# A change to a kernel

A Trainium2 kernel in Tile. Each change is traced through the code before it is run; then its result is given, and at the end why.

## The inputs

From the reference program:

~~~python
D_MODEL = 1024
BATCH = 1
SEQ = 1024
DEPTH = 1
D_MIX = D_MODEL
D_CONV = D_MIX // 2
CONV_GROUPS = 8
CONV_GROUP_DIM = D_CONV // CONV_GROUPS
CONV_WIDTH = 3
GDN_HEADS = 4
GDN_HEAD_DIM = (D_MIX - D_CONV) // GDN_HEADS
GDN_WIDTH = GDN_HEADS * GDN_HEAD_DIM
GDN_CONV_WIDTH = 4
GDN_CHUNK = 64
D_FF = 2816
NORM_EPS = 1e-6
D_IN_PROJ = 3 * D_CONV + 4 * GDN_WIDTH + 2 * GDN_HEADS
kernel_name = 'hybrid_conv_gdn_macaron'
_drawn_inputs = setup_inputs
def setup_inputs(seed: int = 0) -> dict:
    key = jax.random.key(seed)
    ks = jax.random.split(key, 20)
    nrm = lambda k_, shape, fan_in: jax.random.normal(k_, shape, jnp.float32) * (fan_in ** -0.5)
    gain = lambda k_, shape: 1.0 + 0.05 * jax.random.normal(k_, shape, jnp.float32)
    L = DEPTH
    return {
        'x': jax.random.normal(ks[0], (BATCH, SEQ, D_MODEL), jnp.float32),
        'ffn1_norm': gain(ks[1], (L, D_MODEL)),
        'ffn1_w_in': nrm(ks[2], (L, D_MODEL, 2 * D_FF), D_MODEL),
        'ffn1_w_out': nrm(ks[3], (L, D_FF, D_MODEL), D_FF),
        'mix_norm': gain(ks[4], (L, D_MODEL)),
        'w_mix_in': nrm(ks[5], (L, D_MODEL, D_IN_PROJ), D_MODEL),
        'conv_short_w': nrm(ks[6], (L, CONV_WIDTH, D_CONV), CONV_WIDTH),
        'conv_out_norm': gain(ks[7], (L, D_CONV)),
        'gdn_conv_w': nrm(ks[8], (L, GDN_CONV_WIDTH, 3 * GDN_WIDTH), GDN_CONV_WIDTH),
        'gdn_A_log': jnp.log(jax.random.uniform(ks[9], (L, GDN_HEADS), jnp.float32, 1.0, 16.0)),
        'gdn_dt_bias': 1.0 + 0.1 * jax.random.normal(ks[10], (L, GDN_HEADS), jnp.float32),
        'gdn_out_norm': gain(ks[11], (L, GDN_HEAD_DIM)),
        'w_mix_out': nrm(ks[12], (L, D_MIX, D_MODEL), D_MIX),
        'ffn2_norm': gain(ks[13], (L, D_MODEL)),
        'ffn2_w_in': nrm(ks[14], (L, D_MODEL, 2 * D_FF), D_MODEL),
        'ffn2_w_out': nrm(ks[15], (L, D_FF, D_MODEL), D_FF),
        'final_norm': gain(ks[16], (D_MODEL,)),
    }
def setup_inputs(seed=0):
    import zlib
    import numpy as np
    out = dict(_drawn_inputs(seed))
    spreads = {}
    factors = {'gdn_A_log': 3.363, 'gdn_dt_bias': 8.0, 'gdn_out_norm': 3.82, 'ffn2_norm': 3.404}
    for name, (base, spread) in spreads.items():
        noise = np.random.default_rng([zlib.crc32(name.encode()), seed]).standard_normal(out[name].shape)
        drawn = base * np.exp(spread * noise) if base else spread * noise
        out[name] = __import__('jax').numpy.asarray(drawn.astype(out[name].dtype))
    for name, factor in factors.items():
        out[name] = (out[name] * factor).astype(out[name].dtype)
    return out
~~~

## The kernel

This version passes the check below. Parts that the changes do not touch are left out, as marked.

~~~python
from contextlib import ExitStack
import concourse.bass as bass
import concourse.tile as tile
from concourse import mybir
from concourse._compat import with_exitstack
F32 = mybir.dt.float32
F32R = mybir.dt.float32r
AF = mybir.ActivationFunctionType
ALU = mybir.AluOpType
P = 128
D = 1024
T = 1024
KT = D // P
KH = KT // 2
HALF = 512
NH = T // HALF
# ... lines 17 to 19 left out
HEADS = 4
C = 128
NCH = T // C
CPH = NCH // NH
EPS = 1e-6
SLOTS = 56
RAWS = 8
WBUFS = 7
TEMPS = 16
AHEAD_PREP, AHEAD_LOAD = 4, 9
# ... lines 30 to 35 stand in the diff
C_M1 = C_IDB + BLK
C_MB = C_M1 + BLK
C_IND = C_MB + BLK * len(LEVELS)
C_PN = C_IND + 2
C_PP = C_PN + 8
NCONST = C_PP + 8
# ... lines 42 to 50 left out
def tile_hybrid(
    ctx: ExitStack,
    tc: tile.TileContext,
    xT: bass.AP,
    w1_in: bass.AP,
# ... lines 56 to 58 left out
    w_z: bass.AP,
    w_cv: bass.AP,
    w_mo: bass.AP,
    w2_in: bass.AP,
# ... lines 63 to 66 left out
):
    nc = tc.nc
    PS = bass.MemoryType.PSUM
    const = ctx.enter_context(tc.tile_pool(name="const", bufs=1))
    dram = ctx.enter_context(tc.tile_pool(name="dram", bufs=1, space=bass.MemoryType.DRAM))
    wp = ctx.enter_context(tc.tile_pool(name="wp", bufs=1))
    xp = ctx.enter_context(tc.tile_pool(name="xp", bufs=1))
    def slot(dt, name):
        return xp.tile([P, HALF], dt, name=name, tag="s", bufs=SLOTS)
    def raw_tile(name="raw"):
        return wp.tile([P, HALF], F32, name=name, tag="raw", bufs=RAWS)
    def tt_tile(name):
        return wp.tile([P, HALF], F32, name=name, tag="tt", bufs=4)
    def load(src):
        raw = raw_tile()
        tc.keep_in_program_order(nc.sync.dma_start(out=raw, in_=src))
        return raw
    def split(src, alloc, names=("hi", "lo")):
        hi = alloc(F32R, names[0])
        lo = alloc(F32R, names[1])
        tc.keep_in_program_order(nc.scalar.copy(out=hi, in_=src))
        nc.vector.tensor_tensor(out=lo, in0=src, in1=hi.bitcast(F32), op=ALU.subtract)
        return hi, lo
    def wsplit(src):
# ... lines 91 to 106 stand in the diff
        return scope["ps"].tile([P, 512], F32, name=f"ps_{tag}", tag=tag, bufs=bufs)
    def temp(dt, name):
        return temp4(dt, name)[:, 0:HALF]
    def temp4(dt, name):
        return scope["sb"].tile([P, HALF + 4], dt, name=name, tag="t", bufs=scope["temps"])
    vs = const.tile([P, NVEC], F32, name="vs")
    nc.sync.dma_start(out=vs, in_=vec)
    cs = const.tile([P, NCONST], F32, name="cs")
    early = const.tile([P, 1], F32, name="early")
    nc.vector.memset(early, 0.0)
    nc.scalar.activation(out=early, in_=early, func=AF.Square)
# ... lines 118 to 135 left out
    count, queue = [0], []
    def later(n, f):
        queue.append((count[0] + n, f))
    def tick():
        count[0] += 1
        due = [f for n, f in queue if n <= count[0]]
        queue[:] = [e for e in queue if e[0] > count[0]]
        for f in due:
            f()
# ... lines 145 to 153 left out
    class Norm:
        def __init__(self, hh, bank="ps"):
            self.hh, self.acc, self.rb, self.bank, self.waiting = hh, None, None, bank, []
        def square(self, d, eng=None):
            sq = temp(F32, "sq" if self.acc is not None else "nacc")
            nc.scalar.activation(out=sq, in_=self.hh[d], func=AF.Square)
            if self.acc is not None:
                (eng or nc.gpsimd).tensor_tensor(out=self.acc, in0=self.acc, in1=sq, op=ALU.add)
            else:
                self.acc = sq
        def reduce(self):
            cp = psum(self.bank)
            for b in range(4):
                tc.keep_in_program_order(
# ... lines 168 to 170 left out
            nc.vector.tensor_scalar(out=ms, in0=cp[:, 0:4], scalar1=1.0 / D, scalar2=EPS,
                                    op0=ALU.mult, op1=ALU.add)
            self.rs = const.tile([P, 4], F32, name="rs", tag="rs", bufs=4)
            nc.gpsimd.tensor_tensor(out=self.rs, in0=ms, in1=pneg[:, 0:4], op=ALU.pow)
        def spread(self):
            ps = psum(self.bank)
            for b in range(4):
                tc.keep_in_program_order(
                    nc.tensor.matmul(out=ps[:, b * P:(b + 1) * P], lhsT=self.rs[:, b:b + 1].broadcast_to([P, P]),
                                     rhs=ident, start=True, stop=True))
            self.rb = const.tile([P, HALF], F32, name="rb", tag="rb", bufs=2)
            nc.scalar.copy(out=self.rb, in_=ps)
            for f in self.waiting:
                f()
        def after(self, n, m):
            later(n, self.reduce)
            later(n + m, self.spread)
        def then(self, f):
            if self.rb is None:
                self.waiting.append(f)
            else:
                f()
# ... lines 193 to 199 stand in the diff
            hd_ = self.h[0][d]
            xh = slot(F32R, "xh")
            xl = slot(F32R, "xl")
            nc.scalar.activation(out=xh, in_=hd_, func=AF.Copy, scale=self.gain(d))
# ... lines 204 to 238 stand in the diff
                b["S4"][k] = split(s4, slot)
    class Pair:
        def __init__(self, x, norms, srcs, dest, done):
            self.x, self.norms, self.srcs, self.dest, self.done = x, norms, srcs, dest, done
            self.early, self.r, self.t, self.w = False, {}, {}, {}
        def get(self, *names):
            for n in names:
                row, col_ = int(n[1]) - 1, int(n[2]) - 1
                self.r[n] = load(self.srcs[col_][:, row * HALF:(row + 1) * HALF])
        def ready(self, n, src=None):
            self.w[n] = wsplit(self.r[n] if src is None else src)
        def tsum(self, n, p, q, op):
            self.t[n] = tt_tile(n)
            pool_tt(self.t[n], p, q, op)
            self.ready(n, self.t[n])
        def head1(self, first=None):
            self.early = True
            def run():
# ... lines 257 to 263 stand in the diff
                 lambda: self.ready("B21"), lambda: self.get("B21"))
        def body(self):
            r, t = self.r, self.t
            def blocks(n):
                return self.x.b[n]
            def run_p1():
                self.x_ps = psum()
                prod(self.x_ps, self.w.pop("B11"), blocks("A11"), True)
                self.p1 = temp(F32, "p1")
                nc.vector.tensor_tensor(out=self.p1, in0=self.x_ps, in1=self.norms[0].rb, op=ALU.mult)
            def prep_p6():
                t["T1"] = tt_tile("T1")
# ... lines 276 to 283 stand in the diff
                nc.vector.tensor_tensor(out=self.u2, in0=self.y, in1=self.p1, op=ALU.add)
            def run_p5():
                self.z = psum()
                prod(self.z, self.w.pop("T1"), blocks("S1"), True)
            def run_p7():
                prod(self.y, self.w.pop("T3"), blocks("S3"), False)
                u3 = temp(F32, "u3")
                nc.vector.tensor_tensor(out=u3, in0=self.y, in1=self.p1, op=ALU.add)
                nc.vector.tensor_tensor(out=self.dest("C22"), in0=self.z, in1=u3, op=ALU.add)
                self.done("C22")
            def run_p2():
                if not self.early:
                    prod(self.x_ps, self.w.pop("B21"), blocks("A12"), False)
                nc.vector.tensor_tensor(out=self.dest("C11"), in0=self.x_ps, in1=self.norms[0].rb, op=ALU.mult)
                self.done("C11")
            def run_p4():
                prod(self.y, self.w.pop("T4"), blocks("A22"), False)
                nc.vector.tensor_tensor(out=self.dest("C21"), in0=self.y, in1=self.p1, op=ALU.add)
                self.done("C21")
            def run_p3():
                prod(self.z, self.w.pop("B22"), blocks("S4"), False)
                nc.vector.tensor_tensor(out=self.dest("C12"), in0=self.z, in1=self.u2, op=ALU.add)
                self.done("C12")
            early = self.early
            if not early:
                task(run_p1, lambda: self.ready("B11"), lambda: self.get("B11"))
            task(run_p6, prep_p6, lambda: self.get(*["B11"] * early, "B12", "B22"))
            task(run_p5, lambda: self.ready("T1", t["T1"]))
            task(run_p7, lambda: self.tsum("T3", r["B22"], r["B12"], ALU.subtract))
            task(run_p2, None if early else lambda: self.ready("B21"), lambda: self.get("B21"))
            task(run_p4, lambda: self.tsum("T4", r["B21"], t["T2"], ALU.add))
            task(run_p3, lambda: self.ready("B22"))
    def gate_pair(x, norms, w_in, j, gs, store):
        t = {}
        def dest(n):
            t[n] = temp(F32, "g" + n)
            return t[n]
        def done(n):
            if n in ("C11", "C21"):
                nc.scalar.activation(out=t[n], in_=t[n], func=AF.Silu)
            other = {"C11": "C12", "C12": "C11", "C21": "C22", "C22": "C21"}[n]
            if other in t:
                hf = 0 if n in ("C11", "C12") else 1
                g = t["C12"] if hf == 0 else t["C22"]
                nc.vector.tensor_tensor(out=g, in0=g, in1=t["C21" if hf else "C11"], op=ALU.mult)
                gs[j, hf] = g
# ... lines 330 to 336 stand in the diff
            nc.sync.dma_start(out=g_dr[n][k], in_=g)
        def store(j, hf):
            k = j // 2
            if hf == 0:
                put("A11" if j % 2 == 0 else "A12", k, gs[j, 0])
            elif j % 2:
# ... lines 343 to 358 stand in the diff
        return g_dr
    def ffn_out(acc, g_dr, w_out, t1_done, t2_done):
        tsum = {}
        rows = {"B11": (0, 0), "B12": (0, 1), "B21": (1, 0), "B22": (1, 1)}
        def get(n, k):
            row, c = rows[n]
            return load(w_out[2 * k + row][:, c * HALF:(c + 1) * HALF])
        def step(banks, a, b, k, start):
            r, ops = {}, {}
            def loads():
                r["x"] = load(g_dr[a][k])
                for n in {"T1": (), "T3": (), "nT2": ("B11", "B12", "B22"), "T4": ("B21",)}.get(b, (b,)):
                    r[n] = get(n, k)
            def ready():
                if b == "nT2":
                    for n in ("T1", "nT2", "T3"):
                        tsum[n, k] = slot(F32, n)
                    pool_tt(tsum["T1", k], r["B12"], r["B11"], ALU.subtract)
                    pool_tt(tsum["nT2", k], tsum["T1", k], r["B22"], ALU.subtract)
                    pool_tt(tsum["T3", k], r["B22"], r["B12"], ALU.subtract)
                if b == "T4":
                    t = tsum[b, k] = tsum.pop(("nT2", k))
                    pool_tt(t, t, r["B21"], ALU.add)
                ops["x"] = split(r["x"], temp, ("ghi", "glo"))
                ops["w"] = wsplit(tsum[b, k] if b[0] != "B" else r[b])
            def run():
                x, w = ops["x"], ops["w"]
                if start and k == 0:
                    banks[:] = [psum() for _ in range(KH)]
                for d in range(KH):
# ... lines 389 to 391 left out
        def product(banks, a, b, start, *to, then=None, after=None):
            for k in range(NK):
                step(banks, a, b, k, start)
            def add():
# ... lines 396 to 402 left out
                if after is not None:
                    after()
            task(add)
# ... lines 406 to 408 left out
        product(ba, "nS2", "nT2", False, "C21")
        product(bb, "S4", "B22", True, "C12")
        product(ba, "S1", "T1", False, "C12", "C22", after=t1_done)
        product(bb, "S3", "T3", True, "C21", "C22", then=lambda d: t2_done(d + KH))
        product(ba, "A22", "T4", True, "C21", then=t2_done)
    def scoped(stack, name, temps=0):
        scope["sb"] = stack.enter_context(tc.tile_pool(name=name, bufs=1))
        scope["ps"] = stack.enter_context(tc.tile_pool(name=name + "ps", bufs=1, space=PS))
        scope["temps"] = temps
    def residual(src):
        tiles = [[None] * KT for _ in range(NH)]
        def fill():
            for hf in range(NH):
                for d in range(KT):
                    tiles[hf][d] = slot(F32, "h")
                    nc.sync.dma_start(out=tiles[hf][d], in_=src[hf][d])
        return tiles, fill
    h = [[slot(F32, "h") for d in range(KT)] for hf in range(NH)]
    h_dr = [[dram.tile([P, HALF], F32, name=f"h_dr{hf}{d}") for d in range(KT)] for hf in range(NH)]
    with ExitStack() as stack:
        scoped(stack, "f1", TEMPS)
        x = Blocks(h, "ffn1")
        norms = [Norm(h[hf]) for hf in range(NH)]
        firsts = []
        for d in range(KT):
            nc.sync.dma_start(out=h[0][d], in_=xT[0, d])
# ... lines 435 to 453 stand in the diff
        nm = [Norm(acc[hf]) for hf in range(NH)]
        def t1_done():
            for d in range(KT):
                xm.plain1(d)
# ... lines 458 to 466 stand in the diff
        nc.sync.dma_start(out=wba[:, 0:KT, :], in_=w_ba)
        nc.vector.tensor_tensor(out=wba[:, KT:12, :], in0=wba[:, KH:KT, :], in1=wba[:, 0:KH, :], op=ALU.subtract)
        wba2 = const.tile([P, 12, 16], F32R, name="wba2")
        nc.scalar.copy(out=wba2[:, :, 0:8], in_=wba)
        nc.vector.tensor_tensor(out=wba2[:, :, 8:16], in0=wba, in1=wba2[:, :, 0:8].bitcast(F32), op=ALU.subtract)
        ba = const.tile([P, NCH, 8], F32, name="ba")
        def project_ba(hf):
            pb = psum()
            parts = ([(0, "A11"), (KH, "A12")], [(0, "S1"), (KT, "A22")])[hf]
            steps = [(w0 + k, xm.b[n][k][i]) for w0, n in parts for k in range(KH) for i in range(2)]
            for n, (k, v) in enumerate(steps):
# ... lines 478 to 483 stand in the diff
                                    identity=ident[0:16, 0:16])
            ptv = pt[:, 0:16 * CPH].rearrange("p (c e) -> p c e", e=16)
            bl = const.tile([P, CPH, 8], F32, name="bl", tag="bl", bufs=1)
            nc.vector.tensor_copy(out=bl, in_=ptv[:, :, 8:16])
            bah = ba[:, hf * CPH:(hf + 1) * CPH, :]
            if hf == 0:
                nc.vector.tensor_tensor(out=bl, in0=ptv[:, :, 0:8], in1=bl, op=ALU.add)
# ... lines 491 to 496 stand in the diff
            return ap.rearrange("p (c e) -> p c e", e=HEADS)
        beta = small("beta")
        gcol = small("gcol")
        def gates():
            nc.scalar.activation(out=ch(beta), in_=ba[:, :, 0:4], func=AF.Exp, scale=-1.0)
            nc.vector.tensor_scalar(out=beta, in0=beta, scalar1=1.0, scalar2=None, op0=ALU.add)
            nc.vector.reciprocal(out=beta, in_=beta)
            ya = small("ya")
            nc.vector.tensor_tensor(out=ch(ya), in0=ba[:, :, 4:8],
                                    in1=vs[:, V_DT:V_DT + 4].unsqueeze(1).broadcast_to([P, NCH, HEADS]), op=ALU.add)
            ny = small("ny")
            nc.vector.tensor_scalar(out=ny, in0=ya, scalar1=-1.0, scalar2=None, op0=ALU.mult)
            nc.vector.tensor_tensor(out=ny, in0=ny, in1=ya, op=ALU.min)
            nc.scalar.activation(out=ny, in_=ny, func=AF.Exp)
            ealog = small("ealog", 4)
            nc.scalar.activation(out=ealog, in_=vs[:, V_AL:V_AL + 4], func=AF.Exp)
            ut = small("ut")
            nc.vector.tensor_scalar(out=ut, in0=ny, scalar1=2.0, scalar2=None, op0=ALU.add)
            nc.vector.reciprocal(out=ut, in_=ut)
            nc.vector.tensor_tensor(out=ut, in0=ut, in1=ny, op=ALU.mult)
            s2 = small("s2")
            nc.vector.tensor_tensor(out=s2, in0=ut, in1=ut, op=ALU.mult)
            poly = small("poly")
            nc.vector.tensor_scalar(out=poly, in0=s2, scalar1=1.0 / 15, scalar2=1.0 / 13, op0=ALU.mult, op1=ALU.add)
            for n in (11, 9, 7, 5, 3, 1):
                nc.vector.tensor_tensor(out=poly, in0=poly, in1=s2, op=ALU.mult)
                nc.vector.tensor_scalar(out=poly, in0=poly, scalar1=1.0 / n, scalar2=None, op0=ALU.add)
            nc.vector.tensor_tensor(out=poly, in0=poly, in1=ut, op=ALU.mult)
            nc.vector.tensor_scalar(out=ya, in0=ya, scalar1=0.0, scalar2=None, op0=ALU.max)
            nc.vector.scalar_tensor_tensor(out=gcol, in0=poly, scalar=2.0, in1=ya, op0=ALU.mult, op1=ALU.add)
            nc.vector.tensor_scalar(out=gcol, in0=gcol, scalar1=-1.0, scalar2=None, op0=ALU.mult)
            nc.vector.tensor_tensor(out=ch(gcol), in0=ch(gcol),
                                    in1=ealog.unsqueeze(1).broadcast_to([P, NCH, HEADS]), op=ALU.mult)
        qkv_dr = [[dram.tile([P, HEADS, HALF], F32, name=f"qkv_dr{g}{hf}") for hf in range(NH)] for g in range(3)]
        def conv4(n, hf, us):
# ... lines 532 to 534 left out
            else:
                nc.vector.tensor_copy(out=u[:, 0:3], in_=us[0][:, HALF:HALF + 3])
            acc = temp(F32, "cv")
            wc = V_GC + 4 * n
            nc.scalar.activation(out=acc, in_=u[:, 3:HALF + 3], func=AF.Copy, scale=vcol(wc + 3))
            for i in range(3):
                nc.vector.scalar_tensor_tensor(out=acc, in0=u[:, i:i + HALF], scalar=vcol(wc + i), in1=acc,
                                               op0=ALU.mult, op1=ALU.add)
            nc.scalar.activation(out=acc, in_=acc, func=AF.Silu)
            nc.sync.dma_start(out=qkv_dr[n // HEADS][hf][:, n % HEADS, :], in_=acc)
        def qkv_pair(n):
            us = {}
            def dest(name):
                us[name] = temp4(F32, "u")
                return us[name][:, 3:HALF + 3]
            def done(name):
                i = int(name[2]) - 1
                t1, t2 = (us.get(f"C{hf}{i + 1}") for hf in (1, 2))
                if name[1] == "1":
                    conv4(n + i, 0, [t1])
                    if t2 is not None:
                        conv4(n + i, 1, [t1, t2])
                elif t1 is not None:
# ... lines 558 to 577 stand in the diff
    with ExitStack() as stack:
        scoped(stack, "mx")
        mx = scope["sb"]
        rb1 = nm[0].rb
        a21 = []
        for k in range(KH):
            r = tt_tile("h21")
            nc.sync.dma_start(out=r, in_=h_dr[1][k])
            nc.vector.scalar_tensor_tensor(out=r, in0=r, scalar=xm.gain(k), in1=nm[1].rb, op0=ALU.mult, op1=ALU.mult)
            a21.append(split(r, slot))
        xs_all = [xm.b["A11"] + xm.b["A12"], a21 + xm.b["A22"]]
        ring = {n: [slot(F32R if n == "r0" else F32, n) for _ in range(b)]
# ... lines 590 to 592 left out
        def gt_tile(name, bufs=None):
# ... lines 594 to 599 left out
        def per_head(ps, lhs, rhs, start=True, stop=True):
            for t in range(HEADS):
                sl = slice(t * P, (t + 1) * P)
                nc.tensor.matmul(out=ps[:, sl], lhsT=lhs[:, sl], rhs=rhs[:, sl], start=start, stop=stop)
        def flip(src):
            ps = psum("aux")
            for t in range(HEADS):
                sl = slice(t * P, (t + 1) * P)
                nc.tensor.transpose(out=ps[:, sl], in_=src[:, sl], identity=ident)
            return ps
# ... lines 610 to 628 left out
        def small_tile(name, bufs=2):
# ... lines 630 to 641 left out
        def build(c):
# ... lines 643 to 695 left out
            at = dec
# ... lines 697 to 772 left out
        def scan(c):
            hf, ts = c // CPH, slice((c % CPH) * C, (c % CPH + 1) * C)
            kg, qg, v, kd, at, y, gl, bk2, qn, qn2 = chunk.pop(c)
# ... lines 776 to 820 left out
            for t in range(HEADS):
                sl = slice(t * P, (t + 1) * P)
                nc.scalar.activation(out=ot[:, sl], in_=po[:, sl], func=AF.Copy, scale=fac[:, t:t + 1])
# ... lines 824 to 827 left out
            for pr_ in range(2):
                nc.sync.dma_start(out=y_dr[1][hf][pr_][:, :, ts], in_=heads(yt)[:, 2 * pr_:2 * pr_ + 2, :])
            yield
        def conv_norm(acc, t, hf):
            sq = mx.tile([P, HALF], F32, name="sq", tag="cs", bufs=3)
            nc.scalar.activation(out=sq, in_=acc, func=AF.Square)
            def reduce():
                pc2 = psum("mm")
# ... lines 836 to 839 left out
                nc.vector.tensor_scalar(out=ms, in0=pc2[:, 0:8], scalar1=1.0 / 64, scalar2=EPS,
                                        op0=ALU.mult, op1=ALU.add)
                rs = mx.tile([P, 8], F32, name="crs", tag="crs", bufs=2)
                nc.gpsimd.tensor_tensor(out=rs, in0=ms, in1=pneg[:, 0:8], op=ALU.pow)
                later(6, lambda: scale(rs))
            def scale(rs):
                rw = mx.tile([P, HALF], F32, name="rw", tag="cs", bufs=3)
                nc.scalar.copy(out=rw.rearrange("p (e i) -> p e i", i=64), in_=along(rs, 64))
                rb = psum("mm")
                for b in range(4):
                    nc.tensor.matmul(out=rb[:, b * P:(b + 1) * P], lhsT=rw[:, b * P:(b + 1) * P],
                                     rhs=ident, start=True, stop=True)
                nc.vector.scalar_tensor_tensor(out=acc, in0=acc, scalar=vcol(V_CO + t), in1=rb,
# ... lines 853 to 868 stand in the diff
                    wk, ks = w[k // KH], slice(k % KH * P, (k % KH + 1) * P)
                    mm3(ps, wk[0][:, ks], wk[1][:, ks], *xs_all[hf][k], k == 0, k == KT - 1)
                    if k < KT - 1:
                        yield
                evac(hf, ps)
                yield
        def z_steps():
            for t in range(HEADS):
                def evac(hf, ps):
                    s = mx.tile([P, HALF], F32, name="s", tag="cs", bufs=3)
                    if hf == 0:
                        nc.vector.tensor_tensor(out=s, in0=ps, in1=rb1, op=ALU.mult)
                    nc.scalar.activation(out=s, in_=ps if hf else s, func=AF.Silu)
                    nc.sync.dma_start(out=z_dr[hf][:, t, :], in_=s)
                yield from unit_steps(evac)
            z_done.append(True)
        def conv_steps():
            rb2 = slot(F32, "rb2")
            nc.gpsimd.tensor_tensor(out=rb2, in0=rb1, in1=rb1, op=ALU.mult)
            for t in range(4):
                ccs, us, accs = [], [], []
                def evac_c(hf, ps):
                    cc = mx.tile([P, HALF], F32, name="cc", tag="cs", bufs=3)
                    if hf == 0:
                        nc.vector.tensor_tensor(out=cc, in0=ps, in1=rb2, op=ALU.mult)
                    else:
                        nc.scalar.copy(out=cc, in_=ps)
                    ccs.append(cc)
                def evac_h(hf, ps):
                    u = mx.tile([P, HALF + 4], F32, name="u", tag="halo", bufs=2)
                    if hf == 0:
                        nc.vector.memset(u[:, 0:2], 0.0)
                    else:
                        nc.vector.tensor_copy(out=u[:, 0:2], in_=us[0][:, HALF:HALF + 2])
                    nc.vector.tensor_tensor(out=u[:, 2:HALF + 2], in0=ps, in1=ccs[hf], op=ALU.mult)
                    us.append(u)
                    wc = V_CS + 3 * t
                    acc = mx.tile([P, HALF], F32, name="acc", tag="acc", bufs=3)
                    nc.scalar.activation(out=acc, in_=u[:, 2:HALF + 2], func=AF.Copy, scale=vcol(wc + 2))
                    for i in range(2):
                        nc.vector.scalar_tensor_tensor(out=acc, in0=u[:, i:i + HALF], scalar=vcol(wc + i), in1=acc,
                                                       op0=ALU.mult, op1=ALU.add)
                    if hf == 0:
                        nc.gpsimd.tensor_tensor(out=acc, in0=acc, in1=rb1, op=ALU.mult)
                    accs.append(acc)
                def evac_b(hf, ps):
                    nc.vector.tensor_tensor(out=accs[hf], in0=ps, in1=accs[hf], op=ALU.mult)
# ... lines 916 to 922 stand in the diff
        rest = others()
        owed = [0.0]
        def pump(n):
            owed[0] += n
            while owed[0] >= 1:
                owed[0] -= 1
                next(rest, None)
        def drive(main, side, n_main, n_side):
            more = side is not None
            for n, _ in enumerate(main):
                pump(n_main)
                if more and n % 2 == 1:
                    more = next(side, 0) is None
                    pump(n_side)
            if side is not None:
                for _ in side:
                    pump(n_side)
        drive(build(0), None, *PACE[0])
        for c in range(1, NCH):
# ... lines 942 to 952 stand in the diff
        norms2 = [Norm(h2[hf]) for hf in range(NH)]
# ... lines 954 to 973 stand in the diff
                    hn = h2[hf][d]
                    nc.vector.tensor_tensor(out=hn, in0=ps, in1=hn, op=ALU.add)
                    if part == 1:
                        if hf == 0:
# ... lines 978 to 991 stand in the diff
        def scale_out(hf):
            for d in range(KT):
                a = acc[hf][d]
                if d % 2 == 0:
                    nc.scalar.activation(out=a, in_=a, func=AF.Copy, scale=vcol(V_N["final"] + d))
                    nc.gpsimd.tensor_tensor(out=a, in0=a, in1=last[hf].rb, op=ALU.mult)
                else:
                    nc.vector.scalar_tensor_tensor(out=a, in0=a, scalar=vcol(V_N["final"] + d), in1=last[hf].rb,
                                                   op0=ALU.mult, op1=ALU.mult)
                (nc.scalar if hf and d % 2 else nc.sync).dma_start(out=out[hf, d], in_=a)
        def out_t1():
            for d in range(KT):
                last[0].square(d)
            last[0].after(30, 4)
            last[0].then(lambda: scale_out(0))
        ffn_out(acc, g_dr, w2_out, out_t1, lambda d: last[1].square(d, nc.vector))
        run_tasks()
# ... lines 1009 to 1011 left out
        while queue:
            tick()
def _constants(np):
# ... lines 1015 to 1018 left out
    for b in LEVELS:
        cols.append(np.where(((e // b) % 2 == 1) & (f // b == e // b - 1), -1.0, 0.0))
    cols.append(a[:, None] // 64 == np.arange(2)[None, :])
    cols.append(np.full((P, 8), -0.5))
    cols.append(np.where(np.arange(8) < HEADS, 0.5, -0.5)[None, :] + np.zeros((P, 8)))
    return np.concatenate([np.asarray(c, np.float32) for c in cols], axis=1)
def kernel(**inputs):
# ... lines 1026 to 1032 left out
    def w_in(w):
# ... lines 1034 to 1052 left out
        "w_z": col_tiles(wm[:, 3072:3584]),
        "w_cv": col_tiles(wm[:, 0:1536]),
# ... lines 1055 to 1062 left out
    args = [nc.dram_tensor(k, v.shape, mybir.dt.from_np(v.dtype), kind="ExternalInput").ap()
# ... lines 1064 to 1070 left out
~~~

## The check

Each version is built for the chip and then run in the instruction-level simulator with its race detector on. The run must end, and the outputs must be finite and agree with the reference within bounds. A version can fail by a data race, a semaphore race, a deadlock, NaN or inf, wrong values, a read of memory that it has not written, or a refusal by the build. The simulator fills memory that was never written with NaN and refuses most reads of bytes that still belong to an earlier tile. Tile gives a tile its slot at its first write; tiles of one tag take their slots in the order in which the code first writes them, while other ready work may be reordered; a deadlock over slots is found when the kernel is built.

## Change 1, to the kernel above

~~~diff
--- before.py
+++ after.py
@@ -30,6 +30,7 @@
 BLK = 32
 NB = C // BLK
 LEVELS = (2, 4, 8, 16)
+EARLY = 4
 PACE = ((3.5, 0.0), (2.1, 0.2))
 C_ID, C_LE, C_GT, C_ONE = 0, 128, 256, 384
 C_IDB = 512
@@ -91,16 +92,23 @@
         return split(src, lambda dt, name: wp.tile([P, HALF], dt, name=name, tag=name, bufs=WBUFS), ("whi", "wlo"))
     def pool_tt(out, in0, in1, op):
         tc.keep_in_program_order(nc.gpsimd.tensor_tensor(out=out, in0=in0, in1=in1, op=op))
-    tasks = []
+    tasks, done_to = [], [0, 0, 0]
     def task(run=None, prep=None, load=None):
         tasks.append((load, prep, run))
-    def run_tasks():
-        n = len(tasks)
-        for i in range(-AHEAD_LOAD, n):
-            for stage, at in ((0, i + AHEAD_LOAD), (1, i + AHEAD_PREP), (2, i)):
-                if 0 <= at < n and tasks[at][stage] is not None:
-                    tasks[at][stage]()
-        del tasks[:]
+    def run_tasks(to=None, between=None):
+        to = len(tasks) if to is None else to
+        while done_to[2] < to:
+            stage = 2
+            if done_to[1] < min(done_to[2] + AHEAD_PREP + 1, len(tasks)):
+                stage = 0 if done_to[0] < min(done_to[1] + AHEAD_LOAD - AHEAD_PREP + 1, len(tasks)) else 1
+            f = tasks[done_to[stage]][stage]
+            done_to[stage] += 1
+            if f is not None:
+                f()
+            if stage < 2:
+                continue
+            if between is not None:
+                between()
     scope = {}
     def psum(tag="ps"):
         bufs = {"ps": 8, "mm": 4, "aux": 4}[tag]
@@ -193,7 +201,7 @@
     class Blocks:
         def __init__(self, h, which):
             self.h, self.g = h, V_N[which]
-            self.b = {}
+            self.b, self.s1 = {}, []
         def gain(self, d):
             return vcol(self.g + d)
         def plain1(self, d):
@@ -204,35 +212,42 @@
             nc.vector.scalar_tensor_tensor(out=xl, in0=hd_, scalar=self.gain(d), in1=xh.bitcast(F32),
                                            op0=ALU.mult, op1=ALU.subtract)
             self.b.setdefault("A11" if d < KH else "A12", []).append((xh, xl))
-        def normed(self, hf, d, rb):
-            hd_ = self.h[hf][d]
-            nc.vector.scalar_tensor_tensor(out=hd_, in0=hd_, scalar=self.gain(d), in1=rb,
-                                           op0=ALU.mult, op1=ALU.mult)
+        def norm1(self, rb):
+            for d in range(KT):
+                hd_ = self.h[0][d]
+                nc.vector.scalar_tensor_tensor(out=hd_, in0=hd_, scalar=self.gain(d), in1=rb,
+                                               op0=ALU.mult, op1=ALU.mult)
+        def begin2(self, k):
+            h2 = self.h[1]
+            nc.scalar.activation(out=h2[k], in_=h2[k], func=AF.Copy, scale=self.gain(k))
+            s1 = temp(F32, "s1")
+            nc.vector.scalar_tensor_tensor(out=s1, in0=h2[k + KH], scalar=self.gain(k + KH), in1=h2[k],
+                                           op0=ALU.mult, op1=ALU.add)
+            self.s1.append(s1)
         def sums(self, norms):
-            h, b = self.h, self.b
-            for d in range(KT):
-                self.normed(0, d, norms[0].rb)
+            h, b, rb = self.h, self.b, norms[1].rb
             for n in ("S1", "nS2", "S3", "S4", "A22"):
                 b[n] = [None] * KH
-            s1s, s2s = [], []
+            s2s = []
             for k in range(KH):
-                self.normed(1, k, norms[1].rb)
-                self.normed(1, k + KH, norms[1].rb)
-                s1 = temp(F32, "s1")
-                pool_tt(s1, h[1][k], h[1][k + KH], ALU.add)
+                s1 = self.s1[k]
+                nc.vector.tensor_tensor(out=s1, in0=s1, in1=rb, op=ALU.mult)
                 s2 = temp(F32, "s2")
                 nc.vector.tensor_tensor(out=s2, in0=h[0][k], in1=s1, op=ALU.subtract)
                 b["nS2"][k] = split(s2, slot)
-                s1s.append(s1)
                 s2s.append(s2)
             for k in range(KH):
-                b["S1"][k] = split(s1s[k], slot)
+                b["S1"][k] = split(self.s1[k], slot)
+                pool_tt(h[1][k], h[1][k], rb, ALU.mult)
             for k in range(KH):
                 s3 = temp(F32, "s3")
                 pool_tt(s3, h[0][k], h[1][k], ALU.subtract)
                 b["S3"][k] = split(s3, slot)
             for k in range(KH):
-                b["A22"][k] = split(h[1][k + KH], slot)
+                x22 = h[1][k + KH]
+                nc.vector.scalar_tensor_tensor(out=x22, in0=x22, scalar=self.gain(k + KH), in1=rb,
+                                               op0=ALU.mult, op1=ALU.mult)
+                b["A22"][k] = split(x22, slot)
             for k in range(KH):
                 s4 = temp(F32, "s4")
                 pool_tt(s4, h[0][k + KH], s2s[k], ALU.add)
@@ -257,7 +272,12 @@
                 self.x_ps = psum()
                 prod(self.x_ps, self.w.pop("B11"), self.x.b["A11"], True)
                 self.p1 = temp(F32, "p1")
-                nc.scalar.copy(out=self.p1, in_=self.x_ps)
+                norm = self.norms[0]
+                if norm.rb is not None:
+                    nc.vector.tensor_tensor(out=self.p1, in0=self.x_ps, in1=norm.rb, op=ALU.mult)
+                else:
+                    nc.scalar.copy(out=self.p1, in_=self.x_ps)
+                    norm.then(lambda: pool_tt(self.p1, self.p1, norm.rb, ALU.mult))
             task(run, lambda: self.ready("B11", first), None if first is not None else lambda: self.get("B11"))
         def head2(self):
             task(lambda: prod(self.x_ps, self.w.pop("B21"), self.x.b["A12"], False),
@@ -276,8 +296,6 @@
                 pool_tt(t["T1"], r["B12"], r["B11"], ALU.subtract)
                 self.tsum("T2", t["T1"], r["B22"], ALU.subtract)
             def run_p6():
-                if self.early:
-                    pool_tt(self.p1, self.p1, self.norms[0].rb, ALU.mult)
                 self.y = psum()
                 prod(self.y, self.w.pop("T2"), blocks("nS2"), True)
                 self.u2 = temp(F32, "u2")
@@ -330,7 +348,7 @@
                 store(j, hf)
         return Pair(x, norms, (w_in[j, 0], w_in[j, 1]), dest, done)
     G_BLOCKS = ("A11", "A12", "A22", "S1", "nS2", "S3", "S4")
-    def ffn_in(x, norms, w_in, n_early, firsts=None, name="f"):
+    def ffn_in(x, norms, w_in, n_early, firsts=None, name="f", also={}):
         gs = {}
         g_dr = {n: [dram.tile([P, HALF], F32, name=f"{name}{n}{k}") for k in range(NK)] for n in G_BLOCKS}
         def put(n, k, g):
@@ -343,16 +361,27 @@
                 put("A22", k, gs[j, 1])
             if j % 2 and (j, 0) in gs and (j, 1) in gs:
                 a11, a12, a21, a22 = gs[j - 1, 0], gs[j, 0], gs[j - 1, 1], gs[j, 1]
-                s = {n: temp(F32, n) for n in ("S1", "nS2", "S3", "S4")}
-                for n, (p, q, op) in {"S1": (a21, a22, ALU.add), "nS2": (a11, s["S1"], ALU.subtract),
-                                      "S3": (a11, a21, ALU.subtract), "S4": (a12, s["nS2"], ALU.add)}.items():
-                    pool_tt(s[n], p, q, op)
+                s = {}
+                def make(n, p, q, op):
+                    s[n] = temp(F32, n)
+                    pool_tt(s[n], p, q if q is not None else s[{"nS2": "S1", "S4": "nS2"}[n]],
+                            op)
                     put(n, k, s[n])
+                for i, args in enumerate((("S1", a21, a22, ALU.add), ("nS2", a11, None, ALU.subtract),
+                                          ("S3", a11, a21, ALU.subtract), ("S4", a12, None, ALU.add))):
+                    later(8 + 5 * i, lambda args=args: make(*args))
         pairs = [gate_pair(x, norms, w_in, j, gs, store) for j in range(NJ)]
+        n = 0
         for i, p in enumerate(pairs[:n_early]):
             p.head1(firsts[i] if firsts and i < len(firsts) else None)
+            if n in also:
+                task(prep=also[n])
+            n += 1
         for p in pairs[:n_early]:
             p.head2()
+            if n in also:
+                task(prep=also[n])
+            n += 1
         task(lambda: x.sums(norms))
         for p in pairs:
             p.body()
@@ -435,19 +464,25 @@
             if d % 2 == 0:
                 firsts.append(load(w1_in[d // 2, 0][:, 0:HALF]))
         nc.sync.dma_start(out=cs, in_=cst)
-        for d in range(KT):
-            nc.sync.dma_start(out=h[1][d], in_=xT[1, d])
-        for d in range(KT):
-            x.plain1(d)
-        for d in range(KT):
-            norms[0].square(d, nc.vector)
-        norms[0].after(16, 4)
-        def second():
+        def t1_rest():
             for d in range(KT):
-                norms[1].square(d, nc.vector)
-        later(20, second)
-        norms[1].after(25, 4)
-        g_dr = ffn_in(x, norms, w1_in, 4, firsts, name="f1")
+                norms[0].square(d, nc.vector)
+            norms[0].after(24, 4)
+            norms[0].then(lambda: x.norm1(norms[0].rb))
+        def t2_load():
+            for k in range(KH):
+                for d in (k, k + KH):
+                    nc.sync.dma_start(out=h[1][d], in_=xT[1, d])
+        def t2_start():
+            for k in range(KH):
+                for d in (k, k + KH):
+                    norms[1].square(d, nc.vector)
+                x.begin2(k)
+            norms[1].after(20, 4)
+        task(prep=lambda: x.plain1(0))
+        g_dr = ffn_in(x, norms, w1_in, 6, firsts, name="f1",
+                      also={0: lambda: [x.plain1(d) for d in range(1, 4)], 2: lambda: [x.plain1(d) for d in range(4, 8)],
+                            4: t1_rest, 5: t2_load, 7: t2_start})
         acc, fill = residual([[xT[hf, d] for d in range(KT)] for hf in range(NH)])
         task(fill)
         xm = Blocks(acc, "mix")
@@ -458,9 +493,12 @@
                 nm[0].square(d)
                 nc.sync.dma_start(out=h_dr[0][d], in_=acc[0][d])
             nm[0].after(30, 4)
+            nm[0].then(lambda: xm.norm1(nm[0].rb))
         def t2_done(d):
             nm[1].square(d)
             nc.sync.dma_start(out=h_dr[1][d], in_=acc[1][d])
+            if d < KH:
+                xm.begin2(d)
         ffn_out(acc, g_dr, w1_out, t1_done, t2_done)
         task(lambda: nm[1].after(6, 4))
         wba = const.tile([P, 12, 8], F32, name="wba")
@@ -478,6 +516,8 @@
                 nc.tensor.matmul(out=pb[0:16, :], lhsT=wba2[:, k, :], rhs=v, start=(n == 0), stop=(n == len(steps) - 1))
             bas = temp(F32, "bas")
             nc.scalar.copy(out=bas[0:16], in_=pb[0:16, :])
+            later(10, lambda: finish_ba(hf, bas))
+        def finish_ba(hf, bas):
             pt = psum()
             for c in range(CPH):
                 nc.tensor.transpose(out=pt[:, c * 16:(c + 1) * 16], in_=bas[0:16, c * C:(c + 1) * C],
@@ -491,6 +531,7 @@
                 nc.vector.tensor_tensor(out=bah, in0=bl, in1=along(nm[0].rs, 8), op=ALU.mult)
             else:
                 nc.vector.tensor_tensor(out=bah, in0=ptv[:, :, 0:8], in1=bl, op=ALU.add)
+                gates()
         def small(name, n=NCH * HEADS):
             return const.tile([P, n], F32, name=name, tag=name)
         def ch(ap):
@@ -558,20 +599,30 @@
                     conv4(n + i, 1, [t1, t2])
             return Pair(xm, nm, (w_qkv[n], w_qkv[n + 1]), dest, done)
         pairs = [qkv_pair(n) for n in (4, 6, 0, 2, 8, 10)]
-        for p in pairs[:3]:
+        for p in pairs[:EARLY]:
             p.head1()
-        for p in pairs[:3]:
+        for p in pairs[:EARLY]:
             p.head2()
         task(lambda: xm.sums(nm))
-        def with_ba():
-            project_ba(0)
-            project_ba(1)
-            gates()
         for i, p in enumerate(pairs):
             p.body()
-            if i == 0:
-                task(with_ba)
-        run_tasks()
+            if i == 1:
+                task(lambda: project_ba(0))
+            if i == 2:
+                task(lambda: project_ba(1))
+        order = [w_z[t] for t in range(HEADS)] + [w_cv[i * 4 + t] for t in range(4) for i in (1, 2, 0)]
+        loaded, ahead = [], []
+        def load_unit():
+            if order:
+                src = order.pop(0)
+                loaded.append([load(src[:, i * HALF:(i + 1) * HALF]) for i in range(2)])
+        def get_unit():
+            if loaded:
+                ahead.append([wsplit(r) for r in loaded.pop(0)])
+        n_qkv = len(tasks)
+        task(None, get_unit, load_unit)
+        task(None, None, load_unit)
+        run_tasks(n_qkv)
     z_dr = [dram.tile([P, HEADS, HALF], F32, name=f"z_dr{hf}") for hf in range(NH)]
     y_dr = [[[dram.tile([P, 2, HALF], F32, name=f"y_dr{part}{hf}{pr}") for pr in range(2)]
              for hf in range(NH)] for part in range(2)]
@@ -853,16 +904,11 @@
                                                op0=ALU.mult, op1=ALU.mult)
                 nc.sync.dma_start(out=y_dr[0][hf][t // 2][:, t % 2, :], in_=acc)
             later(4, reduce)
-        order = [w_z[t] for t in range(HEADS)] + [w_cv[i * 4 + t] for t in range(4) for i in (1, 2, 0)]
-        ahead, z_done = [], []
-        def get_unit():
-            src = order.pop(0)
-            raws = [load(src[:, i * HALF:(i + 1) * HALF]) for i in range(2)]
-            ahead.append([wsplit(r) for r in raws])
+        z_done = []
         def unit_steps(evac):
             w = ahead.pop(0)
-            if order:
-                get_unit()
+            load_unit()
+            get_unit()
             for hf in range(NH):
                 ps = psum("mm")
                 for k in range(KT):
@@ -916,7 +962,6 @@
                     conv_norm(accs[hf], t, hf)
                 for evac in (evac_c, evac_h, evac_b):
                     yield from unit_steps(evac)
-        get_unit()
         def others():
             yield from z_steps()
             yield from conv_steps()
@@ -942,11 +987,6 @@
             drive(build(c), scan(c - 1), *PACE[1])
         for _ in rest:
             pass
-        drive(scan(NCH - 1), None, 0, 0)
-        while queue:
-            tick()
-    with ExitStack() as stack:
-        scoped(stack, "f2", TEMPS)
         h2 = [[None] * KT for _ in range(NH)]
         h2_dr = [[dram.tile([P, HALF], F32, name=f"h2_dr{hf}{d}") for d in range(KT)] for hf in range(NH)]
         x2 = Blocks(h2, "ffn2")
@@ -954,20 +994,23 @@
         def mix_out(part, hf):
             ys, ws, w = [], [], {}
             def loads(u):
-                if u == 0:
+                if u == 0 and part == 0:
                     ys[:] = [load(y_dr[part][hf][k // 2][:, k % 2, :]) for k in range(4)]
                 w[u] = [load(w_mo[part, u][:, i * HALF:(i + 1) * HALF]) for i in range(2)]
             def ready(u):
                 if u == 0:
+                    if part == 1:
+                        ys[:] = [load(y_dr[part][hf][k // 2][:, k % 2, :]) for k in range(4)]
                     ys[:] = [split(y, slot) for y in ys]
                 w[u] = [wsplit(r) for r in w[u]]
+                if part == 0:
+                    for d in (2 * u, 2 * u + 1):
+                        h2[hf][d] = slot(F32, "h2")
+                        tc.keep_in_program_order(nc.scalar.dma_start(out=h2[hf][d], in_=h_dr[hf][d]))
             def run(u):
                 for dd in range(2):
                     d = 2 * u + dd
-                    if part == 0:
-                        hn = h2[hf][d] = slot(F32, "h2")
-                        nc.sync.dma_start(out=hn, in_=h_dr[hf][d])
-                    ps = psum()
+                    ps = psum("ps" if part else "mm")
                     for k in range(4):
                         wk, sl = w[u][k // 2], slice((k % 2 * 2 + dd) * P, (k % 2 * 2 + dd + 1) * P)
                         mm3(ps, wk[0][:, sl], wk[1][:, sl], *ys[k], k == 0, k == 3)
@@ -978,14 +1021,33 @@
                             x2.plain1(d)
                         norms2[hf].square(d)
                         nc.sync.dma_start(out=h2_dr[hf][d], in_=hn)
+                        if hf == 1 and d >= KH:
+                            x2.begin2(d - KH)
             for u in range(4):
                 task(lambda u=u: run(u), lambda u=u: ready(u), lambda u=u: loads(u))
             if part == 1:
                 task(lambda: norms2[hf].after(6, 4))
-        for part in range(2):
-            for hf in range(NH):
-                mix_out(part, hf)
-        g_dr = ffn_in(x2, norms2, w2_in, 3, name="f2")
+                if hf == 0:
+                    norms2[0].then(lambda: x2.norm1(norms2[0].rb))
+        run_tasks()
+        final_scan = scan(NCH - 1)
+        for n in range(12):
+            tick()
+            if n % 4 == 3:
+                next(final_scan)
+        mix_out(0, 0)
+        mix_out(0, 1)
+        n_mix = len(tasks)
+        mix_out(1, 0)
+        mix_out(1, 1)
+        run_tasks(n_mix, lambda: next(final_scan, None))
+        for _ in final_scan:
+            pass
+        while queue:
+            tick()
+    with ExitStack() as stack:
+        scoped(stack, "f2", TEMPS)
+        g_dr = ffn_in(x2, norms2, w2_in, EARLY, name="f2")
         acc, fill = residual(h2_dr)
         task(fill)
         last = [Norm(acc[hf]) for hf in range(NH)]
~~~

### Trace

1. The hunks in order.
- `EARLY = 4` is a new constant.
- `run_tasks` becomes resumable. `done_to` counts loads, preps and runs, `to` bounds the runs, and `between` is called after each run.
- `Blocks` gains `norm1` and `begin2`, and `sums` now reads `self.s1`, which takes temps of tag "t".
- `head1` multiplies `p1` by `rb` itself or through `norm.then`, and `run_p6` loses that multiply.
- `store` delays its sums with `later`. `ffn_in` takes `also`.
- The f1 prologue becomes prep tasks. `nm[0].then`, `xm.begin2` and `finish_ba` are added, and `gates` moves.
- The unit weight loads move before "mx" as `load_unit`/`get_unit`.
- `mix_out` moves partly into "mx". Part 0 uses bank "mm", part 1 loads `ys` in `ready`, and `h2` loads go on the ACT queue.

2. The new task loop against the old one. Before run i, preps go up to `done_to[2] + AHEAD_PREP + 1` = i+5, so through index i+4. Before prep p, loads go up to `done_to[1] + 6`, so through index p+5. The old loop at i had loads through i+9 and preps through i+4, which is the same distance. Lists end at `len(tasks)`. A task's load always precedes its own prep, which closes the loop by itself.

3. Resumption. `run_tasks(n_qkv)` sees n_qkv+2 tasks. Before run n_qkv-1 the preps reach n_qkv+2, so both `load_unit` calls and one `get_unit` have run. `loaded` then holds unit 1 and `ahead` holds unit 0. The first `unit_steps` pops unit 0, loads unit 2 and splits unit 1. The last trip finds `order` and `loaded` empty, and both functions guard that. The unit indexing is consistent.

4. Does `p1` get its factor exactly once? With `rb` set, the DVE multiplies from PSUM. With `rb` unset, ACT copies and `norm.then` appends one Pool multiply on SBUF operands. `spread` calls the waiting functions after it writes `rb`. `p1` is SBUF in both cases, so Pool never touches PSUM, as the Trainium skill on PSUM requires. Each path multiplies once.

5. Algebra of `begin2` and `sums`. `begin2` leaves h[1][k] = g·h and s1 = g·h[k+4] + g·h[k]. `sums` multiplies s1 by `rb`, h[1][k] by `rb`, and x22 by gain and `rb`. These are the old values. `self.s1` must have four entries: `t2_start` gives k = 0..3, `t2_done(d)` for d < KH gives four after both half-2 tiles (the product before the last runs d+KH first), and the mix gives d-KH = 0..3. `square` of h[1][k] precedes the scaling in each caller. The values agree.

6. Does any `temp` run while scope "mx" has `temps` 0? `begin2` and `square` for the second FFN are in `run(u)` of part 1, which lies beyond n_mix, so they run under "f2". Part 0 preps use `slot` and `wsplit` from xp and wp, and part 0 runs use "mm", which exists in "mx". The scope suits each call.

7. Is `y_dr[1]` read before `scan(NCH-1)` is issued? Number the mix tasks 0..3 (part 0, hf 0), 4..7 (part 0, hf 1), 8..11 (part 1, hf 0), 12 (norm), 13..16 (part 1, hf 1), 17 (norm). `run_tasks(n_mix)` with n_mix at 8 preps through 11. The `ready` of task 8 reads `y_dr[1][0]`, written by chunks 0..3, which were issued long before. Task 13 is prepped before run 9, after the scan is drained. The DRAM order holds.

8. The move changes the order of the raw ring, which has `RAWS = 8`. The `load` calls, in code order:
- For p = 8, loads through p+5 = 13 precede prep 8.
- Part 1 loads issue only `w[u]`, two raws each: task 8 → W8a, W8b; 9 → two; 10 → two; 11 → two; 12 has no load; 13 → two.
- Raws of tasks 0..7 are already split, since preps 0..7 come earlier.
- At the start of `ready(0)` for task 8, ten unsplit raws have been written in code order: eight fill the ring and W13a, W13b wait.

9. Next, `ready(0)` runs `ys[:] = [load(y_dr[part][hf][k // 2][:, k % 2, :]) for k in range(4)]`. That is four more tiles of tag "raw", behind W13a and W13b. Then `ys[:] = [split(y, slot) for y in ys]`, and only after it `w[u] = [wsplit(r) for r in w[u]]`.

10. Can a slot come free for `ys`? The eight holders are W8..W11. A raw is released after its `split` readers: `tc.keep_in_program_order(nc.scalar.copy(out=hi, in_=src))` and the DVE subtract, which reads `hi`. The first candidate is W8a. Its ACT copy is kept in program order after the four ACT copies of `ys`. Those need the `ys` DMAs, which need raw slots, and two slots must first go to W13a and W13b. The chain is: `ys` copy ← `ys` load ← free raw slot ← W8 copy ← `ys` copy. That is a cycle.

11. Could other order rescue it? Tiles of one tag take slots in code order, so `ys` cannot overtake W8..W13. The sync loads are also marked to stay in program order. The W8 copy cannot overtake, since both copies pass through the same marked line in `split`. W9..W11 are split by later preps, further behind. The old `loads(u)` put the four `ys` before the two `w`, the same order as the splits, so a ring of any depth drained in order; part 0 still does. Only part 1 inverts load order and split order.

12. Is the count robust? `len(tasks)` covers both part 1 halves, since they are appended before `run_tasks(n_mix, ...)`, so the end clip does not shorten the load window. Even without W13, W8..W11 alone fill all 8 slots. The same happens at task 13: loads for 13..16 fill eight before its `ys`.

13. Remaining places, briefly. Delayed sums in `store` allocate each temp at its own use, and a sum reads `s["S1"]` after it is made. `finish_ba(1)` calls `gates` after both halves of `ba`. `h2` loads on ACT are ordinary HWDGE DMAs, legal per the Trainium skill on DMA. Slot lifetimes in "s" rest partly on left-out lines and were not counted.

14. Weighing. Data order, algebra and scopes close. The raw ring cycle at prep of the first part 1 task does not, and it holds on every schedule that honours the marked order. It concerns slots, so the build should find it before any run. The forecast is a deadlock.

Verdict before the run: it deadlocks (chance of passing: 9 in 100).

### Result

The version deadlocked.

~~~text
DeadlockException: Deadlock detected!
Tile raw_11778 (needed by I-11779, InstDMACopy from kernel.py::83) is waiting for a slot of tag 'raw' (without tag= or offset=, a tile's tag is its name) of pool 'wp' (bufs=8); all of that tag's slots are held by raw_11566, raw_11568, raw_11582, raw_11584, raw_11650, raw_11652, raw_11694, raw_11696.
If the tiles on a line above must be live at the same time, raise bufs= for their tag or give some of them another tag.
  line 1128, in kernel: with _tile.TileContext(nc) as tc:
~~~

## Trying a fix

Steps 8 to 10 of the trace found this fault. The eight holders of tag 'raw' (`bufs=8`) fit the eight weight tiles of tasks 8 to 11, and raw_11778 is likely the first weight tile of task 13. A repair needs `ys` outside that ring and off the sync loads waiting for it.

~~~diff
--- before.py
+++ after.py
@@ -1001,5 +1001,8 @@
                 if u == 0:
                     if part == 1:
-                        ys[:] = [load(y_dr[part][hf][k // 2][:, k % 2, :]) for k in range(4)]
+                        ys[:] = [tt_tile("y") for _ in range(4)]
+                        for k in range(4):
+                            tc.keep_in_program_order(
+                                nc.scalar.dma_start(out=ys[k], in_=y_dr[part][hf][k // 2][:, k % 2, :]))
                     ys[:] = [split(y, slot) for y in ys]
                 w[u] = [wsplit(r) for r in w[u]]
~~~

The four `ys` tiles fill the four "tt" slots, which the splits of `a21` released earlier and the splits of `ys` release again before the second FFN needs them. The raw ring then holds only weights, split in load order. On the ACT queue the loads stand behind nothing that waits for W13, and they still follow the drained scan for task 13. The remaining risk is a later fault in "f2" or in slots of tag "s" that the deadlock hid. Chance of passing: 77 in 100.

The patched version passed the check.

The run confirms that `ys` in tag "tt", loaded on the ACT queue, cures the fault, and that the rest of the change passes with it; the patched version was not run on a chip. The cause and the part of the forecast on "f2" and tag "s" were rightly hedged. The patch keeps the change whole. It makes `ys` share four "tt" slots. The mark on the ACT loads may be more than needed, since no run tested them without it, and no run tested the queue and the tag apart. The try's "needs" is too strong: the message names another way, more `bufs`. By the count at task 8, ten weight tiles and one `ys` at a time would take 11 raw slots, but whether SBUF has room for them was not tested.

## Why change 1 failed

The rule: where ordered instructions release the tiles of a ring, the tiles have to be first written in the order of those releases, or the ring has to hold each tile that is to be released sooner together with all unreleased tiles first written ahead of it. It comes from the slot order in the stated check and from `tc.keep_in_program_order` in `split`. Before the change `loads(u)` issued `ys` ahead of `w[u]`, the order in which `ready` splits them.

On a chip. The build stops while the instructions are being ordered, so no program exists and nothing reaches a chip.

The trace in hindsight. Steps 8 to 10 decided it, and they hold. Recounted, loads go through p+5 = 13 at prep 8, and tasks 8, 9, 10, 11 and 13 give 5 × 2 = 10 raws. Step 12's remark holds too: the first eight alone fill the ring. The message gives as the waiter's source line 83, the `dma_start` in `load` that every such load shares, so that the waiter belongs to task 13 stays likely. The pass of the patched version bears out the algebra and scopes of steps 3 to 6 and the places in step 13, whose tag "s" lifetimes rested on left-out lines.

To carry over. When a change moves a load, or an instruction that releases its tile, for example from a load stage into a prep stage, compare the order in which the tiles of its tag are first written with the ordered instructions that release them, counting the run-ahead loads against `bufs`.
